# A change to a kernel

A Trainium2 kernel in raw Bass. Each change is traced through the code before it is run; then its result is given, and at the end why.

## The inputs

From the reference program:

~~~python
D_MODEL = 1024
BATCH = 1
SEQ = 128
DEPTH = 2
DEC_BATCH = 1
DEC_SEQ = 256
PAST_LEN = 128
GRID_W = 64
N_EVEN = (DEPTH + 1) // 2
N_ODD = DEPTH // 2
ROPE_THETA = 10000.0
Q_BLOCK = 128
EPS = 1e-6
DN_ALPHA = (2 * DEPTH) ** 0.25
DN_BETA = (8 * DEPTH) ** -0.25
H_A = 4
D_A = 64
H_B = 8
B_NOPE = 64
B_ROPE = 32
B_V = 64
B_QRANK = 256
B_KVRANK = 128
H_C = 8
G_C = 2
D_C = 64
H_D = 8
D_D = 64
NA_ROWS = 8
NA_COLS = 16
PEER_HEADS = 8
PEER_KEYS = 128
PEER_EXPERTS = PEER_KEYS * PEER_KEYS
PEER_DKEY = 256
PEER_TOPK = 16
PEER_CHUNK = 128
EVEN_SIZES = (H_A * 2 * D_A, H_A * 2 * D_A, H_A * 2 * D_A, B_QRANK, B_KVRANK, B_ROPE)
ODD_SIZES = (H_C * D_C, G_C * D_C, G_C * D_C, H_D * D_D, H_D * D_D, H_D * D_D)
EVEN_IN = 3 * H_A * 2 * D_A + B_QRANK + B_KVRANK + B_ROPE
ODD_IN = H_C * D_C + 2 * G_C * D_C + 3 * H_D * D_D
EVEN_MIX = H_A * 2 * D_A + H_B * B_V
ODD_MIX = H_C * D_C + H_D * D_D
kernel_name = 'hybrid_diffusion_prefix_step'
~~~

The reference program's inputs, by name, type and shape:

~~~text
x_prompt: float32 [1, 128, 1024]
x_sample: float32 [1, 256, 1024]
cache_a_k: float32 [1, 1, 128, 4, 2, 64]
cache_a_v: float32 [1, 1, 128, 4, 128]
cache_b_ckv: float32 [1, 1, 128, 128]
cache_b_kr: float32 [1, 1, 128, 32]
cache_c_k: float32 [1, 1, 128, 2, 64]
cache_c_v: float32 [1, 1, 128, 2, 64]
cache_d_k: float32 [1, 1, 128, 8, 64]
cache_d_v: float32 [1, 1, 128, 8, 64]
c: float32 [1, 1024]
c_ctx: float32 [1024]
w_mod: float32 [2, 1024, 6144]
b_mod: float32 [2, 6144]
ln1_g: float32 [2, 1024]
ln1_b: float32 [2, 1024]
ln2_g: float32 [2, 1024]
ln2_b: float32 [2, 1024]
ev_w_in: float32 [1, 1024, 1952]
ev_lam_q1: float32 [1, 64]
ev_lam_k1: float32 [1, 64]
ev_lam_q2: float32 [1, 64]
ev_lam_k2: float32 [1, 64]
ev_g_sub: float32 [1, 128]
ev_g_cq: float32 [1, 256]
ev_w_uq: float32 [1, 256, 768]
ev_g_ckv: float32 [1, 128]
ev_w_ukv: float32 [1, 128, 1024]
ev_w_out: float32 [1, 1024, 1024]
od_w_in: float32 [1, 1024, 2304]
od_g_qn: float32 [1, 64]
od_g_kn: float32 [1, 64]
od_rpb: float32 [1, 8, 15, 31]
od_w_out: float32 [1, 1024, 1024]
pk_w_q: float32 [2, 1024, 2048]
pk_k1: float32 [2, 128, 128]
pk_k2: float32 [2, 128, 128]
pk_u: float32 [2, 16384, 1024]
pk_v: float32 [2, 16384, 1024]
~~~

## The kernel

This version passes the check below. Parts that the changes do not touch are left out, as marked.

~~~python
from contextlib import ExitStack
import concourse.bass as bass
from concourse import mybir
F32 = mybir.dt.float32
U32 = mybir.dt.uint32
F32R = mybir.dt.float32r
F16 = mybir.dt.float16
ALU = mybir.AluOpType
ACT = mybir.ActivationFunctionType
AX = mybir.AxisListType
P = 128
D = 1024
KC = D // P
NT = 3
TOK = NT * P
LAYERS = 2
# ... lines 17 to 20 left out
RING = 4
HEADS = 8
TOPK = 16
KEYS = 128
STOK = TOK - P
# ... lines 26 to 30 left out
BUILT = 62
ROWS = 6
FULL = 4
# ... lines 34 to 39 stand in the diff
N_CQ, N_CKV, N_KR, N_AQ, N_AK, N_AV = 0, 256, 384, 512, 1024, 1536
MODS = LAYERS * 6 * KC
MOD_FIRST = 4
MOD_STAGES = {"mod_b": (4, 8), "mod_c": (12, 6), "mod_d": (18, 6)}
C_ID, C_IOTA, C_ONES, C_N = 0, 128, 256, 384
# ... lines 45 to 63 left out
SLAB = 44096
Q_G = SLAB - KEYS * STOK
# ... lines 66 to 75 left out
Q_ID = Q_EQ + 2048
# ... lines 77 to 91 left out
Q_IT = Q_IOE + KEYS // 2
Q_SW = Q_IT + 2 * STOK
Q_RING = Q_G - ROWS * D
# ... lines 95 to 107 stand in the diff
    **dict.fromkeys(("sc_ps", "p_ready", "pT_ready", "pT_ps", "o_ps", "o_ready", "mx"), [24, 24, 24, 24]),
    **dict.fromkeys(("rows_ps",), [2, 2, 2, 2]),
    **dict.fromkeys(("g_ps", "g_ready", "oh_ready", "e1_ready"), [PIECES, PIECES]),
    **dict.fromkeys(("gelu", "w_ready"), [128, 128]),
    **dict.fromkeys(("row_used",), [256, 256]),
    **dict.fromkeys(("hp_ps", "hp_ready"), [2, 2]),
    **dict.fromkeys(("p_rows", "p_dots", "p_gelu"), [1, 1]),
# ... lines 115 to 122 left out
def since(name, n):
    return sum(SIGNALS[name][:n])
def build(nc, a):
    ctx = ExitStack()
    with ctx:
        sems = {}
        def sem(name):
            if name not in sems:
                sems[name] = ctx.enter_context(nc.semaphore(name))
            return sems[name]
        def sb(name, n):
            return ctx.enter_context(nc.sbuf_tensor(name, [P, n], F32))
# ... lines 135 to 137 left out
        X = sb("x", 3 * D)
        def sbr(name, n):
            return ctx.enter_context(nc.sbuf_tensor(name, [P, n], F32R))
        def in_slab(name, first, n):
            return nc.alloc_sbuf_tensor_at(name, [P, n], F32R, offset=slab_at + 4 * first)
        ring_hi, ring_lo = (in_slab(name, S_HI + RING * 1024 * i, RING * 1024) for i, name in
                            enumerate(("ring_hi", "ring_lo")))
        x_hi, x_lo = (in_slab(name, S_HI + 2 * RING * 1024 + KC * TOK * i, KC * TOK) for i, name in
                      enumerate(("x_hi", "x_lo")))
        const = sb("const", C_N)
        rows = sb("rows", R_N)
# ... lines 149 to 154 stand in the diff
        mv = sb("mv", 6)
        rstd = sb("rstd", 3)
        nmean = sb("nmean", 3)
        nm = sb("nm", 24)
        nms = sb("nms", 24)
        rs = sb("rs", 24)
# ... lines 161 to 163 left out
        ss2 = sb("ss2", 32)
        ps = ctx.enter_context(nc.psum_tensor("ps", [P, 8, 512], F32))
# ... lines 166 to 169 left out
        ident = const[:, C_ID:C_ID + 128]
        iota = const[:, C_IOTA:C_IOTA + 128]
        ones = const[:, C_ONES:C_ONES + 128]
        Xv = X[:, :].rearrange("p (t d) -> p t d", t=NT)
# ... lines 174 to 176 left out
        def modulated(n, k, kn, t):
            if n % 2 == 0:
                return HF[:, k:kn, P * t:P * t + P]
            return HFS[:, k:kn, P * t - P:P * t] if t else HFP[:, k:kn, :]
        xh = x_hi[:, :].rearrange("p (k t) -> p k t", k=KC)
        xl = x_lo[:, :].rearrange("p (k t) -> p k t", k=KC)
        modv = mod[:, :].rearrange("p (c l j k) -> p l j k c", c=2, l=LAYERS, j=6)
        def gate_room(n):
            return ar(Q_GT if n % 2 else A_GT, 2 * D).rearrange("p (c d) -> p c d", c=2)
        def norm_room(n):
            return ar(Q_LN if n % 2 else A_LN, 2 * D)
# ... lines 188 to 191 left out
        def f32(x):
            return x.bitcast(F32)
# ... lines 194 to 202 left out
        OA = ar(Q_OA, 4 * OA_N).bitcast(F16).rearrange("p (b j e t) -> p b j e t", b=2, j=2, e=KEYS)
# ... lines 204 to 206 left out
        PR = ar(A_PR, 3 * 2304).rearrange("p (t n) -> p t n", t=NT)
# ... lines 208 to 211 left out
        CB = ar(A_CB, 256)
# ... lines 213 to 222 left out
        SC = ar(A_SC, 2 * TOK).rearrange("p (j t) -> p j t", j=2)
# ... lines 224 to 247 left out
        def split_turn(c):
            return split_turns[c]
# ... lines 250 to 262 left out
            return l * row_slot.count(row_slot[r]) + row_slot[:r + 1].count(row_slot[r])
        def loaded(pos):
# ... lines 265 to 275 stand in the diff
            return sem(f"slot_hi{pos}")
        def lo_done(pos):
            return sem(f"slot_lo{pos}")
        def used(pos):
            return sem(f"slot_used{pos}")
        COND = (0, 1, 1)
# ... lines 282 to 329 left out
        def _(sp):
            def load(c, src):
# ... lines 332 to 334 left out
                elif c - RING in raw:
                    sp.wait_ge(used(pos), turn_of(c - RING))
                else:
                    sp.wait_ge(lo_done(pos), split_turn(c - RING))
                sp.dma_start(slot[pos], src).then_inc(loaded(pos), 16)
# ... lines 340 to 342 left out
            def position_bias(n):
                r, h = n // HEADS, n % HEADS
                src = bass.AP(a["rpb"].tensor, (h * 15 + 7 - r) * 4096, [[64, 64], [4096, 4], [1, 64]])
                p0 = 64 * (r % 2)
                dst = BIAS[p0:p0 + 64, r // 2, h, :].rearrange("p (a c) -> p a c", a=4)
                sp.dma_start(dst, src).then_inc(sem("bias_in"), 16)
# ... lines 349 to 351 left out
            for l in range(LAYERS):
                stream(("in", l), a[f"w_in{l}"])
                for stage in (("mod_b", "mod_c"), ("mod_d",))[l]:
                    first, groups = MOD_STAGES[stage]
                    src = a["w_mod"][RING * first:RING * (first + groups)]
# ... lines 357 to 385 left out
        @block.gpsimd
        def _(pool):
# ... lines 388 to 393 stand in the diff
            pool.dma_start(uq_w[:, :].rearrange("p (k n) -> p k n", k=2),
                           a["w_uq"].rearrange("(k p) n -> p k n", p=P)).then_inc(sem("uw_in"), 16)
            pool.dma_start(ukv_w[:, :], a["w_ukv"]).then_inc(sem("uw_in"), 16)
            def store(dst, src, name):
                pool.dma_start(dst, src).then_inc(sem(name), 16)
            def low(c):
                pos = c % RING
                pool.wait_ge(hi_done(pos), split_turn(c))
                pool.tensor_tensor(slot_lo[pos], slot[pos], f32(slot_hi[pos]), ALU.subtract
                                   ).then_inc(lo_done(pos), 1)
            def split(first, last):
                for c in range(first, min(last, total)):
                    if c not in raw:
                        low(c)
            def ahead(stage, first=0, last=None):
                split(start[stage] + first + RING, start[stage] + (size[stage] if last is None else last) + RING)
            def features(n):
# ... lines 411 to 427 stand in the diff
                    last = max(i for i in range(r) if row_slot[i] == at)
                    pool.wait_ge(sem("row_used"), since("row_used", l) + last + 1)
# ... lines 430 to 445 left out
            for l in range(LAYERS):
# ... lines 447 to 476 left out
                for stage in (("mod_b", "mod_c"), ("mod_d",))[l]:
                    ahead(stage)
                pool.wait_ge(sem(f"state{l}"), 64)
                pool.wait_ge(sem("o_ready"), since("o_ready", n + 1) + 24)
                norm_rows(n)
                pool.dma_start(ktab[:, :].rearrange("p (j n) -> p j n", j=2),
# ... lines 483 to 501 stand in the diff
        def _(pe):
            mm = pe.matmul
            pe.wait_ge(sem("silu_ready"), 1)
            def parts(out, x, y, first, last, check=False):
                mm(out, x[0], y[0], start=first, stop=False, skip_group_check=check)
                mm(out, x[0], y[1], start=False, stop=False, skip_group_check=check)
                return mm(out, x[1], y[0], start=False, stop=last, skip_group_check=check)
            def turn(name, src, first_wait):
                for t in range(NT):
# ... lines 511 to 518 stand in the diff
                    r = slice(256 * (n // 2), 256 * (n // 2) + 256)
                    ins = mm(ps[32 * j:32 * j + 32, 6 + g % 2, r], cs[:, 32 * k:32 * k + 32], w[:, 256 * j:256 * j + 256],
                             start=(n % 2 == 0), stop=(n % 2 == 1))
# ... lines 522 to 528 left out
            for g in range(MOD_FIRST):
# ... lines 530 to 535 left out
                if g == 0:
                    pe.wait_ge(sem("const_in"), 16)
                    turn("h_turned", lambda t, c: Xv[:, t, c:c + P], lambda t: pe.wait_ge(sem("x_in"), 16))
# ... lines 539 to 542 left out
            def mod_chunk(stage, n):
# ... lines 544 to 548 left out
                mod_products(g, q, slot[c % RING]).then_inc(used(c % RING), 1)
# ... lines 550 to 553 left out
            def project(stage, width, columns, between=None):
                groups = (width + 511) // 512
                def share(g, q, t):
                    n = in_width(stage[1], g) if stage[0] == "in" else 512
                    pos = (start[stage] + 4 * g + q) % RING
                    r = slice(P * t, P * t + P)
                    for k in range(2):
                        w = slice(512 * k, 512 * k + n)
                        ins = parts(ps[:, t + 3 * (g % 2), 0:n], (xh[:, 2 * q + k, r], xl[:, 2 * q + k, r]),
                                    (slot_hi[pos][:, w], slot_lo[pos][:, w]), q == 0 and k == 0, q == 3 and k == 1)
                    return ins
                for g in range(groups):
                    c = start[stage] + 4 * g
# ... lines 567 to 573 stand in the diff
                                if q == 0:
                                    bank_free(t)
                                if g == 0 and q == 0:
                                    columns(t)
                                ins = share(g, q, t)
                            ins.then_inc(used((c + q) % RING), 1)
                    else:
                        for t in range(NT):
                            bank_free(t)
                            for q in range(4):
                                if t == 0:
                                    pe.wait_ge(lo_done((c + q) % RING), split_turn(c + q))
                                ins = share(g, q, t)
                                if t == NT - 1:
                                    ins.then_inc(used((c + q) % RING), 1)
# ... lines 589 to 592 left out
            def wait_h(n, t=NT - 1):
                pe.wait_ge(sem("xlo_dve"), since("xlo_dve", n) + t + 1)
                pe.wait_ge(sem("xlo_pool"), since("xlo_pool", n) + t + 1)
            def columns_of(c, out, first=0):
                pos = c % RING
                pe.wait_ge(lo_done(pos), split_turn(c))
# ... lines 599 to 602 left out
                ins.then_inc(used(pos), 1)
            def attention(l, g, mods=None):
                d, nq, nk, place, _ = group(l, g)
# ... lines 606 to 655 left out
            def latent():
# ... lines 657 to 662 left out
                for b in range(4):
                    src = PR[:, b, N_CKV:N_CKV + 128] if b < 3 else CB[:, 0:128]
# ... lines 665 to 719 left out
            def experts(l):
# ... lines 721 to 730 left out
                def hidden(b):
# ... lines 732 to 738 left out
                    ins.then_inc(used(c % RING), 1)
                def outer(b):
# ... lines 741 to 748 left out
                    ins.then_inc(used(c % RING), 1)
# ... lines 750 to 761 left out
                for b in range(SPILL, KEYS):
                    if b + 1 < KEYS:
                        hidden(b + 1)
                    m = b - KEYS + 4
# ... lines 766 to 768 left out
                        gate(2 * l + 1, m // 2, m % 2, 0)
                    outer(b)
# ... lines 771 to 777 stand in the diff
                        mod_chunk("mod_b", m)
                pe.wait_ge(sem("pr_evicted"), since("pr_evicted", l + 1))
# ... lines 780 to 798 left out
                def second_gate():
                    for q in range(2):
                        pe.wait_ge(sem("gt_evicted"), since("gt_evicted", n) + q + 1)
# ... lines 802 to 808 stand in the diff
                experts(l)
        @block.scalar
        def _(act):
            fn = act.activation
            act.wait_ge(sem("cT_in"), 16)
            csv = cs[:, :].rearrange("p (k r) -> p k r", k=KC)[:, :, 0:2]
            ctv = cT[:, :].rearrange("p (k c) -> p k c", k=KC)
            act.wait_ge(sem("pad_set"), 1)
            fn(csv, ctv, ACT.Exp, scale=-1.0).then_inc(sem("silu_exp"), 1)
            def mod_rows(g):
                if g >= 2:
                    act.wait_ge(sem("mod_turned"), g - 1)
                fn(MROW[:, g % 2, :], ps[:, 6 + g % 2, :], ACT.Copy).then_inc(sem("mod_rows"), 1)
# ... lines 822 to 825 left out
            fn(lam[:, 2:4], lam[:, 0:2], ACT.Exp).then_inc(sem("lam_exp"), 1)
            def high(c):
                pos = c % RING
                wait_loaded(act, c)
                fn(slot_hi[pos], slot[pos], ACT.Copy).then_inc(hi_done(pos), 1)
            def done(c):
                act.wait_ge(used(c % RING), turn_of(c))
                if c + RING < total and c + RING not in raw:
                    high(c + RING)
            def mod_done(stage, n):
# ... lines 836 to 858 stand in the diff
                   ).then_inc(sem("gt_evicted"), 1)
            def attention(l, g, mods=None):
                d, nq, nk, _, scale = group(l, g)
                for n in range(1, nq + nk, 2):
                    act.wait_ge(sem("qk_ps"), since("qk_ps", 2 * l + g) + n + 1)
                    if n < nq:
                        fn(QT[0:d, n, :], ps[0:d, 6 + n % 2, 0:TOK], ACT.Copy).then_inc(sem("qkT_act"), 1)
# ... lines 866 to 868 left out
                    else:
                        fn(KT[0:d, n - nq, :], ps[0:d, 6 + n % 2, :], ACT.Copy).then_inc(sem("qkT_act"), 1)
                biased = l == 1 and g == 1
                for n in range(PAIRS + 1):
                    if n < PAIRS:
                        for i in (2 * n, 2 * n + 1):
# ... lines 875 to 880 left out
                            src = SC[:, i % 2, 0:kn] if in_sb else ps[:, i % 2, 0:kn]
                            fn(PB[:, i % 2, 0:kn], src, ACT.Exp, bias=nms[:, i:i + 1], scale=1.0 if in_sb else scale,
                               accum_out=rs[:, i:i + 1]).then_inc(sem("p_ready"), 1)
                    if n:
                        for m in (2 * n - 2, 2 * n - 1):
# ... lines 886 to 890 left out
                            fn(PT[:, m % 2, 0:kn], ps[:, 2 + m % 2, 0:kn], ACT.Copy).then_inc(sem("pT_ready"), 1)
# ... lines 892 to 895 left out
            def root(dst, src, scale, wait, done, pieces=1):
                act.wait_ge(sem(wait), pieces)
                fn(dst, src, ACT.Sqrt, scale=scale, bias=epsc).then_inc(sem(done), 1)
            def queries(l):
                for q in range(2):
                    act.wait_ge(sem("hp_ps"), since("hp_ps", l) + q + 1)
                    fn(HP[:, 512 * q:512 * q + 512], ps[:, 4 + q, :], ACT.Copy).then_inc(sem("hp_ready"), 1)
                for c in range(17):
                    if c < 16:
                        g = start["q", l] + c
                        act.wait_ge(used(g % RING), turn_of(g))
                        if c >= 2:
                            act.wait_ge(sem("s_ps"), since("s_ps", l) + c - 1)
                        fn(ar(Q_QS, 2 * TOK)[:, TOK * (c % 2):TOK * (c % 2) + TOK], ps[:, 6 + c % 2, 0:TOK],
                           ACT.Copy).then_inc(sem("qs_ready"), 1)
# ... lines 911 to 918 left out
            def experts(l):
                at = {name: since(name, l) for name in ("g_ps",)}
                def gelu(b):
                    c = u_chunk(l, b)
                    act.wait_ge(used(c % RING), turn_of(c))
                    if GLS <= b < SPILL:
                        act.wait_ge(sem(f"gl_stored{b % GLS}"), 16 * ((SPILL // GLS - 1) * l + b // GLS))
                    if b >= SPILL:
                        c = start["uv", l] + 2 * SPILL - GLS + b - SPILL if b < SPILL + GLS else v_chunk(l, b - GLS)
                        act.wait_ge(used(c % RING), turn_of(c))
                    fn(GL[:, b % GLS, :], ps[:, 6 + b % 2, 0:STOK], ACT.Gelu).then_inc(sem("gelu"), 1)
# ... lines 930 to 936 left out
                def exponents(i, first, n):
                    act.wait_ge(sem("tv_ready"), since("tv_ready", l) + i + 1)
                    fn(ar(Q_TV + first, n), ar(Q_TV + first, n), ACT.Exp).then_inc(sem("tv_exp"), 1)
                for b in range(SPILL):
# ... lines 941 to 945 left out
                    if b == PLAIN - 1:
                        for q in range(3):
                            act.wait_ge(sem("pick_ps"), since("pick_ps", l) + q + 1)
                            fn(IT16[:, q, :] if q < 2 else SW, ps[:, 3 + q, 0:STOK], ACT.Copy,
                               scale=1.0 if q < 2 else G_SCALE).then_inc(sem("it_ready"), 1)
# ... lines 951 to 953 left out
                for b in range(SPILL, KEYS):
                    if b == SPILL:
                        gelu(b)
                    if b + 1 < KEYS:
                        gelu(b + 1)
                    if b == SPILL + 16:
                        act.wait_ge(sem("p_dots"), l + 1)
                        fn(WSEL, HSEL, ACT.Gelu).then_inc(sem("p_gelu"), 1)
# ... lines 962 to 968 stand in the diff
                act.wait_ge(sem("var"), since("var", n) + t + 1)
                fn(rstd[:, t:t + 1], mv[:, 2 * t + 1:2 * t + 2], ACT.Sqrt, bias=epsc).then_inc(sem("std"), 1)
            def normalize(n, t):
                deviation(n, t)
                act.wait_ge(sem("factors"), since("factors", n) + t + 1)
# ... lines 974 to 985 stand in the diff
                    if not last:
                        for q in range(4):
                            done(start["in", l] + 4 * g + q)
                    if l == 0 and g == 1:
                        root(ss2[:, 0:3], ss[:, 0:3], 1 / 256, "cq_ss", "cq_root")
                        root(ss2[:, 3:6], ss[:, 3:6], 1 / 128, "ckv_ss", "ckv_root")
                    for t in range(NT):
                        if last and t < NT - 1:
                            act.wait_ge(sem("rows_ps"), since("rows_ps", n) + t + 1)
                        elif last:
                            c = start["in", l] + 4 * g + 3
                            act.wait_ge(used(c % RING), turn_of(c))
# ... lines 998 to 1004 left out
                if l == 0:
                    for m in range(4):
                        mod_done("mod_b", m)
                    for k in range(2):
                        act.wait_ge(sem("c_ps"), k + 1)
                        fn(cqT[:, TOK * k:TOK * k + TOK], ps[:, k, 0:TOK], ACT.Copy).then_inc(sem("cT_ready"), 1)
                    act.wait_ge(sem("c_ps"), 3)
                    fn(ckvT[:, :], ps[:, 2, :], ACT.Copy).then_inc(sem("cT_ready"), 1)
# ... lines 1013 to 1020 left out
                    for b in range(4):
                        for q in range(2):
# ... lines 1023 to 1025 left out
                            fn(VR[:, b, 256 * q:256 * q + 256].rearrange("p (h n) -> p h n", h=4), kv[:, :, 1, :],
                               ACT.Copy).then_inc(sem("up_ready"), 1)
# ... lines 1028 to 1030 left out
                    for m in range(28, 32):
                        mod_done("mod_b", m)
                attention(l, 1, None if l else ("mod_c", 0))
# ... lines 1034 to 1040 stand in the diff
                for c in range(4):
# ... lines 1042 to 1057 stand in the diff
            def link(ins):
                linked[0] += 1
                ins.then_inc(sem("dve_link"), 1)
                dve.wait_ge(sem("dve_link"), linked[0])
            tt, ts, stt = dve.tensor_tensor, dve.tensor_scalar, dve.scalar_tensor_tensor
# ... lines 1063 to 1065 left out
            csv = cs[:, :].rearrange("p (k r) -> p k r", k=KC)[:, :, 0:2]
            ctv = cT[:, :].rearrange("p (k c) -> p k c", k=KC)
            link(ts(csv, csv, 1.0, None, ALU.add))
            link(dve.reciprocal(csv, csv))
            tt(csv, csv, ctv, ALU.mult).then_inc(sem("silu_ready"), 1)
# ... lines 1071 to 1077 stand in the diff
                link(tt(ar(A_TMP + 64 * j, 64), lq(2 * j), lq(2 * j + 1), ALU.mult))
            dve.tensor_reduce(lam[:, 0:2], ar(A_TMP, 128).rearrange("p (j n) -> p j n", j=2), AX.X, ALU.add
                              ).then_inc(sem("lam_dots"), 1)
            def mod_columns(g):
                dve.wait_ge(sem("mod_turned"), g + 1)
                mv3 = mod[:, :].rearrange("p (c m) -> p c m", c=2)
                tt(mv3[:, :, 4 * g:4 * g + 4], ps[:, 6 + g % 2, 0:8].rearrange("p (m c) -> p c m", c=2),
                   bmod[:, 4 * g:4 * g + 4].unsqueeze(1).to_broadcast([P, 2, 4]), ALU.add
                   ).then_inc(sem("mod_ready"), 1)
            for g in range(MOD_FIRST):
                mod_columns(g)
            dve.wait_ge(sem("lam_exp"), 1)
# ... lines 1090 to 1110 stand in the diff
                    tt(diag_room(n, c).rearrange("p (k n) -> p k n", k=KC),
                       ident.unsqueeze(1).to_broadcast([P, KC, P]),
                       modv[:, l, 3 * w + 2, :, c:c + 1].to_broadcast([P, KC, P]), ALU.mult
                       ).then_inc(sem("diag"), 1)
            def out_columns(l):
                for b in range(6):
# ... lines 1117 to 1127 stand in the diff
                def residual(t):
                    sampled = n % 2 == 0 or t > 0
                    if n % 2:
                        if t:
                            c = v_chunk(n // 2, KEYS - 1)
                            dve.wait_ge(used(c % RING), turn_of(c))
                    else:
                        c = start["out", n // 2]
                        if t == 0:
                            dve.wait_ge(used((c + 3) % RING), turn_of(c + 3))
                        if t < NT - 1:
                            dve.wait_ge(sem("rows_ps"), since("rows_ps", n + 1) + t + 1)
                        else:
                            dve.wait_ge(used((c + 7) % RING), turn_of(c + 7))
                    for q in range(2):
                        ins = tt(tmp[:, 512 * q:512 * q + 512],
                                 ps[:, t + 3 * q, :] if sampled else HP[:, 512 * q:512 * q + 512],
                                 gtv[:, COND[t], 512 * q:512 * q + 512], ALU.mult)
                    link(ins)
                    link(stt(Xv[:, t, :], Xv[:, t, :], ALPHA, tmp, ALU.mult, ALU.add))
                    for q in range(2):
                        ins = dve.bn_stats(stat[:, 12 * t + 6 * q:12 * t + 6 * q + 6], Xv[:, t, 512 * q:512 * q + 512])
                    link(ins)
                    dve.bn_aggr(mv[:, 2 * t:2 * t + 2], stat[:, 12 * t:12 * t + 12]).then_inc(sem("var"), 1)
                def factors(t):
                    dve.wait_ge(sem("std"), since("std", n) + t + 1)
                    link(dve.reciprocal(rstd[:, t:t + 1], rstd[:, t:t + 1]))
                    stt(nmean[:, t:t + 1], mv[:, 2 * t:2 * t + 1], -1.0, rstd[:, t:t + 1], ALU.mult, ALU.mult
                        ).then_inc(sem("factors"), 1)
                def gain(t):
                    dve.wait_ge(sem("centred"), since("centred", n) + t + 1)
                    tt(Xv[:, t, :], Xv[:, t, :], lnv[:, 0, :], ALU.mult).then_inc(sem("scaled"), 1)
# ... lines 1160 to 1173 stand in the diff
                def over(v):
                    return v.unsqueeze(1).to_broadcast([P, heads, v.shape[-1]])
                tt(tmp[:, :, 0:half], x[:, :, half:2 * half], over(sinv[:, 0:half]), ALU.mult)
                link(tt(tmp[:, :, half:2 * half], x[:, :, 0:half], over(sinv[:, half:2 * half]), ALU.mult))
                link(tt(x, x, over(cosv), ALU.mult))
                ins = tt(x, x, tmp, ALU.add)
                if done:
                    ins.then_inc(sem(done), 1)
# ... lines 1182 to 1185 left out
            def prep0():
                dve.wait_ge(sem("pr_evicted"), since("pr_evicted", 0) + 3)
                dve.wait_ge(sem("table_in"), 16)
                for at, w, off, r, name in ((N_CQ, 256, 0, R_CQ, "cq"), (N_CKV, 128, 3, R_CKV, "ckv")):
                    x = PR[:, :, at:at + w]
                    tmp = TMP[:, 0:3 * w].rearrange("p (t n) -> p t n", t=NT)
                    link(tt(tmp, x, x, ALU.mult))
                    dve.tensor_reduce(ss[:, off:off + 3], tmp, AX.X, ALU.add).then_inc(sem(f"{name}_ss"), 1)
# ... lines 1194 to 1205 left out
                for b in range(4):
                    src = PR[:, b, N_KR:N_KR + 32] if b < 3 else CB[:, 128:160]
# ... lines 1208 to 1212 left out
            def prep1():
# ... lines 1214 to 1216 left out
                tmp = TMP[:, 0:1920].rearrange("p (t h n) -> p t h n", t=NT, h=10)
                sv = ss[:, 0:30].rearrange("p (t h) -> p t h", t=NT)
                link(tt(tmp, x, x, ALU.mult))
                dve.tensor_reduce(sv, tmp, AX.X, ALU.add).then_inc(sem("c_ss"), 1)
# ... lines 1221 to 1236 left out
            def squares(t):
                if t == 0:
                    dve.wait_ge(sem("o_ready"), since("o_ready", 0) + 24)
                tmp = TMP[:, 0:512].rearrange("p (h n) -> p h n", h=4)
# ... lines 1241 to 1244 left out
                dve.tensor_reduce(ss[:, 4 * t:4 * t + 4], tmp, AX.X, ALU.add).then_inc(sem("sub_ss"), 1)
# ... lines 1246 to 1253 left out
            def attention(l, g, mods=None):
                d, nq, nk, _, scale = group(l, g)
# ... lines 1256 to 1270 left out
                for n in range(PAIRS + 2):
# ... lines 1272 to 1287 left out
                    if n >= 2:
# ... lines 1289 to 1293 left out
                        for m in (2 * n - 4, 2 * n - 3):
# ... lines 1295 to 1298 left out
                            dst, src = out_rows(l, t, c0, dv), ps[:, 4 + m % 2, off:off + dv]
                            if l == 0 and g == 0 and j % 2:
                                dve.wait_ge(sem("o_ready"), since("o_ready", 2 * l + g) + m)
                                stt(dst, src, rr[:, m:m + 1], dst, ALU.mult, ALU.add).then_inc(sem("o_ready"), 1)
                            else:
                                ts(dst, src, rr[:, m:m + 1], None, ALU.mult).then_inc(sem("o_ready"), 1)
# ... lines 1305 to 1313 left out
            def retrieve(l):
# ... lines 1315 to 1348 left out
                def winners(first, last):
# ... lines 1350 to 1358 left out
                    tt(Tf[:, m], Tf[:, m], ss[:, m].unsqueeze(2).to_broadcast([P, HEADS * (last - first), TOPK]),
                       ALU.subtract).then_inc(sem("tv_ready"), 1)
# ... lines 1361 to 1387 left out
                first, second = ar(Q_ID, P), ar(Q_ID + NT * P, P)
# ... lines 1389 to 1397 left out
            def experts(l):
# ... lines 1399 to 1402 left out
                def one_hots(p):
# ... lines 1404 to 1408 left out
                    high, low = OA[:, p % 2, 0], OA[:, p % 2, 1]
                    tt(low, over(0), IOT[:, :, :], ALU.is_equal).then_inc(sem("e1_ready"), 1)
# ... lines 1411 to 1414 left out
                    tt(low, low, over(3), ALU.mult).then_inc(sem("oh_ready"), 1)
                def product(b):
# ... lines 1417 to 1421 left out
                    stt(w, w, 1.0 / G_SCALE, G[:, b, :], ALU.mult, ALU.mult).then_inc(sem("w_ready"), 1)
# ... lines 1423 to 1431 left out
                def accumulate(k):
                    row_in(P + k)
                    x = row[row_slot[P + k]]
                    if k:
                        dve.wait_ge(sem("row_used"), at["row_used"] + P + k)
                        stt(HP, x, WSEL[:, k:k + 1], HP, ALU.mult, ALU.add).then_inc(sem("row_used"), 1)
                    else:
                        ts(HP, x, WSEL[:, 0:1], None, ALU.mult).then_inc(sem("row_used"), 1)
# ... lines 1440 to 1465 left out
                        sums += 1
                dve.wait_ge(sem("row_used"), at["row_used"] + 2 * P)
# ... lines 1468 to 1473 stand in the diff
                attention(l, 0, ("mod_d", 0) if l else ("mod_b", 4))
# ... lines 1475 to 1483 stand in the diff
def kernel(**inputs):
    import numpy as np
# ... lines 1486 to 1488 left out
    g = {k: np.asarray(v) for k, v in inputs.items()}
    f = np.float32
    def columns(w, n):
        w = w.reshape(8, 128, n // 128, 128)
        return np.ascontiguousarray(w.transpose(2, 1, 0, 3)).reshape(n // 128, 128, 1024)
# ... lines 1494 to 1523 left out
    arrays = {
        "x": np.concatenate([g["x_prompt"][0], g["x_sample"][0]]),
        "const": const,
        "cT": np.stack([g["c_ctx"], g["c"][0]]).reshape(2, 8, 128).transpose(2, 1, 0).reshape(128, 16),
        "b_mod": g["b_mod"].reshape(96, 128).T,
        "table": table,
        "lam": np.concatenate([g["ev_lam_q1"][0], g["ev_lam_k1"][0], g["ev_lam_q2"][0], g["ev_lam_k2"][0]]),
# ... lines 1531 to 1536 stand in the diff
        "w_q": np.stack([columns(g["pk_w_q"][l], 2048) for l in range(2)]),
        "u": g["pk_u"].reshape(2, 128, 128, 8, 128).transpose(0, 2, 4, 3, 1).reshape(2, 128, 128, 1024),
        "u_rows": g["pk_u"].reshape(32768, 1024),
        "v": g["pk_v"].reshape(2, 128, 128, 1024).transpose(0, 2, 1, 3),
        "keys": np.stack([g["pk_k1"].transpose(0, 2, 1), g["pk_k2"].transpose(0, 2, 1)], 2),
# ... lines 1542 to 1569 left out
~~~

## The check

Each version is built for the chip and then run in the instruction-level simulator with its race detector on. The run must end, and the outputs must be finite and agree with the reference within bounds. A version can fail by a data race, a semaphore race, a deadlock, NaN or inf, wrong values, a read of memory that it has not written, or a refusal by the build. The simulator fills memory that was never written with NaN and refuses most reads of bytes that still belong to an earlier tile.

## Change 1, to the kernel above

~~~diff
--- before.py
+++ after.py
@@ -34,6 +34,7 @@
 EARLY_DOTS = 0
 MIDDLE_DOTS = 84
 GLS = 4
+XLO = 5
 G_SCALE = 16384.0
 IN_W = (2048, 2304)
 NARROW = 416
@@ -95,13 +96,13 @@
 assert Q_SW + STOK <= Q_RING + FULL * D and Q_ROWS <= Q_RING
 A_MOD = A_KT - 16 * 1024
 A_GT, A_LN, A_DIAG, A_WORK = A_QT, A_KT, A_P, A_QT + 2 * D
-Q_GT, Q_LN, Q_DIAG, Q_WORK = Q_G, Q_G + 2 * D, Q_G + 4 * D, Q_G + 5 * D
+Q_LN, Q_GT, Q_DIAG, Q_WORK = Q_G, Q_G + 2 * D, Q_G + 4 * D, Q_G + 5 * D
 SIGNALS = {
     **dict.fromkeys(("h_turned",), [6, 6, 6, 6]),
     **dict.fromkeys(("diag",), [2, 2, 2, 2]),
     **dict.fromkeys(("gt_ps", "gt_evicted"), [4, 4, 4, 4]),
-    **dict.fromkeys(("h_act", "xhi_act", "xlo_dve", "xlo_pool"), [3, 3, 3, 3]),
-    **dict.fromkeys(("var", "std", "factors", "centred", "scaled"), [3, 3, 3, 3]),
+    **dict.fromkeys(("h_act", "h_dve", "xhi_act", "xlo_dve", "xlo_pool"), [3, 3, 3, 3]),
+    **dict.fromkeys(("var", "std", "factors", "centred"), [3, 3, 3, 3]),
     **dict.fromkeys(("qk_ps",), [8, 16, 5, 8]),
     **dict.fromkeys(("qkT_dve",), [4, 8, 3, 4]),
     **dict.fromkeys(("qkT_act",), [4, 8, 2, 4]),
@@ -149,6 +150,7 @@
         mod = sb("mod", MODS * 2)
         bmod = sb("bmod", MODS)
         cT = sb("cT", 16)
+        lncol = sb("lncol", 64)
         cs = sb("cs", KC * 32)
         pick = sb("pick", 2)
         stat = sb("stat", 3 * 12)
@@ -265,11 +267,11 @@
             return sem(f"slot_loaded{pos}")
         def wait_loaded(engine, c):
             engine.wait_ge(loaded(c % RING), 16 * turn_of(c))
-        def wait_x(engine, n, t):
+        def wait_y(engine, t):
             if t < NT - 1:
-                engine.wait_ge(sem(f"x_ready{n}"), t + 1)
+                engine.wait_ge(sem("y_ready"), t + 1)
             else:
-                engine.wait_ge(sem("x_last"), n)
+                engine.wait_ge(sem("y_last"), 1)
         def first_mod(n):
             return ar(A_MOD + 1024 * n, 1024)
         def hi_done(pos):
@@ -388,6 +390,7 @@
             pool.dma_start(cT[:, :], a["cT"]).then_inc(sem("cT_in"), 16)
             pool.dma_start(const[:, :], a["const"]).then_inc(sem("const_in"), 16)
             pool.dma_start(bmod[:, :], a["b_mod"]).then_inc(sem("small_in"), 16)
+            pool.dma_start(lncol[:, :], a["lncol"]).then_inc(sem("small_in"), 16)
             pool.dma_start(rows[:, :], a["rows"].partition_broadcast(P)).then_inc(sem("small_in"), 16)
             pool.dma_start(ar(A_TMP + 256, 256), a["lam"].partition_broadcast(P)).then_inc(sem("small_in"), 16)
             pool.dma_start(Xv, a["x"].rearrange("(t p) d -> p t d", p=P)).then_inc(sem("x_in"), 16)
@@ -411,17 +414,17 @@
                 for t in range(NT):
                     pool.wait_ge(sem("xhi_act"), since("xhi_act", n) + t + 1)
                     r = slice(P * t, P * t + P)
-                    pool.tensor_tensor(xl[:, 4:8, r], modulated(n, 4, 8, t), f32(xh[:, 4:8, r]), ALU.subtract
+                    pool.tensor_tensor(xl[:, XLO:, r], modulated(n, XLO, KC, t), f32(xh[:, XLO:, r]), ALU.subtract
                                        ).then_inc(sem("xlo_pool"), 1)
                     if n == 0 and t == 0:
                         low(1)
             def norm_rows(n):
                 pool.dma_start(norm_room(n), a["ln"][n:n + 1, :].rearrange("a n -> (a n)").partition_broadcast(P)
                                ).then_inc(sem("ln_in"), 16)
-            def norm_bias(n, t):
-                pool.wait_ge(sem("scaled"), since("scaled", n) + t + 1)
-                pool.tensor_tensor(Xv[:, t, :], Xv[:, t, :], norm_room(n)[:, D:2 * D], ALU.add
-                                   ).then_inc(sem(f"x_ready{n + 1}"), 1)
+            def last_bias(t):
+                pool.wait_ge(sem("scaled"), t + 1)
+                pool.tensor_tensor(Xv[:, t, :], Xv[:, t, :], norm_room(3)[:, D:2 * D], ALU.add
+                                   ).then_inc(sem("y_ready"), 1)
             def gather(l, r):
                 at = row_slot[r]
                 if at in row_slot[:r]:
@@ -483,19 +486,16 @@
                                a["keys"][l]).then_inc(sem("keys_in"), 16)
                 ahead(("out", l), 0, 4)
                 first = start["q", l]
-                norm_bias(n, 0)
                 low(first)
-                norm_bias(n, 1)
-                low(first + 1)
                 features(n + 1)
-                low(first + 2)
-                low(first + 3)
+                for c in range(first + 1, first + RING):
+                    low(c)
                 ahead(("q", l))
                 experts(l)
-                for t in range(NT - 1):
-                    norm_bias(n + 1, t)
+            for t in range(NT - 1):
+                last_bias(t)
             for t in range(NT):
-                wait_x(pool, 2 * LAYERS, t)
+                wait_y(pool, t)
                 store(a["y"][P * t:P * t + P, :], Xv[:, t, :], "y_out")
             pool.wait_ge(sem("y_out"), 16 * NT)
         @block.tensor
@@ -511,8 +511,10 @@
                     first_wait(t)
                     for q in range(2):
                         for k in range(4):
-                            ins = pe.transpose(ps[:, 2 * t + q, P * k:P * k + P], src(t, P * (4 * q + k)), ident)
+                            ins = pe.transpose(ps[:, t + 3 * q, P * k:P * k + P], src(t, P * (4 * q + k)), ident)
                         ins.then_inc(sem(name), 1)
+            def wait_centred(n, t):
+                pe.wait_ge(sem("centred"), since("centred", n) + t + 1)
             def mod_products(g, n, w):
                 for j in range(4):
                     k = 4 * (n % 2) + j
@@ -567,7 +569,18 @@
                     def bank_free(t):
                         if g >= 2:
                             pe.wait_ge(sem("pr_evicted"), since("pr_evicted", stage[1]) + NT * (g - 2) + t + 1)
-                    if g < groups - 1:
+                    if g == 0 and stage[0] == "in":
+                        for tiles in ((0, 1), (2,)):
+                            for q in range(4):
+                                if tiles[0] == 0:
+                                    pe.wait_ge(lo_done((c + q) % RING), split_turn(c + q))
+                                for t in tiles:
+                                    if q == 0:
+                                        columns(t)
+                                    ins = share(g, q, t)
+                                if t == NT - 1:
+                                    ins.then_inc(used((c + q) % RING), 1)
+                    elif g < groups - 1:
                         for q in range(4):
                             pe.wait_ge(lo_done((c + q) % RING), split_turn(c + q))
                             for t in range(NT):
@@ -771,7 +784,7 @@
             for l in range(LAYERS):
                 n = 2 * l
                 if l:
-                    turn("h_turned", lambda t, c: Xv[:, t, c:c + P], lambda t: wait_x(pe, n, t))
+                    turn("h_turned", lambda t, c: Xv[:, t, c:c + P], lambda t: wait_centred(n - 1, t))
                 project(("in", l), IN_W[l], lambda t: wait_h(n, t))
                 if l == 0:
                     for m in range(4):
@@ -802,7 +815,7 @@
                         gate(n, 1, q, 6 + q)
                 project(("out", l), D, lambda t: pe.wait_ge(sem("oT_ready"), since("oT_ready", l) + 2 * t + 2),
                         second_gate)
-                turn("h_turned", lambda t, c: Xv[:, t, c:c + P], lambda t: wait_x(pe, n + 1, t))
+                turn("h_turned", lambda t, c: Xv[:, t, c:c + P], lambda t: wait_centred(n, t))
                 wait_h(n + 1)
                 prompt_rows(l)
                 retrieve(l)
@@ -836,23 +849,23 @@
                 done(start[stage] + n)
                 if n % 4 == 3:
                     mod_rows(MOD_STAGES[stage][0] + n // 4)
-            def features(n):
-                l, w = n // 2, n % 2
+            def wait_features(n):
                 act.wait_ge(sem("mod_ready"), (4, 12, 16, 24)[n])
                 if n:
+                    act.wait_ge(sem("combined"), n)
                     act.wait_ge(sem(f"state{(n - 1) // 2}"), 64)
-                for t in range(NT):
-                    r = slice(P * t, P * t + P)
-                    act.wait_ge(sem("h_turned"), since("h_turned", n) + 2 * t + 2)
-                    for k in range(4):
-                        ins = fn(modulated(n, 4 + k, 5 + k, t)[:, 0, :], ps[:, 2 * t + 1, P * k:P * k + P], ACT.Identity,
-                                 scale=modv[:, l, 3 * w + 1, 4 + k, COND[t]:COND[t] + 1],
-                                 bias=modv[:, l, 3 * w, 4 + k, COND[t]:COND[t] + 1])
-                    ins.then_inc(sem("h_act"), 1)
-                    act.wait_ge(sem("h_act"), since("h_act", n) + t + 1)
-                    fn(xh[:, 4:8, r], modulated(n, 4, 8, t), ACT.Copy).then_inc(sem("xhi_act"), 1)
-                    if n == 0 and t == 0:
-                        high(1)
+            def feature_half(n, t):
+                l, w = n // 2, n % 2
+                act.wait_ge(sem("h_turned"), since("h_turned", n) + 2 * t + 2)
+                for k in range(4, KC):
+                    ins = fn(modulated(n, k, k + 1, t)[:, 0, :], ps[:, t + 3, P * k - 512:P * k - 512 + P], ACT.Identity,
+                             scale=modv[:, l, 3 * w + 1, k, COND[t]:COND[t] + 1],
+                             bias=modv[:, l, 3 * w, k, COND[t]:COND[t] + 1])
+                ins.then_inc(sem("h_act"), 1)
+            def feature_high(n, t):
+                act.wait_ge(sem("h_act"), since("h_act", n) + t + 1)
+                act.wait_ge(sem("h_dve"), since("h_dve", n) + t + 1)
+                fn(xh[:, :, P * t:P * t + P], modulated(n, 0, KC, t), ACT.Copy).then_inc(sem("xhi_act"), 1)
             def gate_row(n, m, bank):
                 act.wait_ge(sem("gt_ps"), since("gt_ps", n) + m + 1)
                 fn(gate_room(n)[:, m // 2, 512 * (m % 2):512 * (m % 2) + 512], ps[:, bank, :], ACT.Copy
@@ -962,7 +975,7 @@
                     m = b - KEYS + 4
                     if m >= 0:
                         gate_row(2 * l + 1, m, 0)
-                for c in range(start["uv", l] + 2 * KEYS - RING, start["uv", l] + 2 * KEYS):
+                for c in range(start["uv", l] + 2 * KEYS - RING, start["uv", l] + 2 * KEYS - 2):
                     done(c)
             epsc = lam[:, 5:6]
             def deviation(n, t):
@@ -974,12 +987,18 @@
                 fn(Xv[:, t, :], Xv[:, t, :], ACT.Identity, scale=rstd[:, t:t + 1], bias=nmean[:, t:t + 1]
                    ).then_inc(sem("centred"), 1)
             high(0)
+            wait_features(0)
+            feature_half(0, 0)
+            feature_half(0, 1)
+            feature_high(0, 0)
+            high(1)
+            feature_high(0, 1)
+            feature_half(0, 2)
+            feature_high(0, 2)
+            high(2)
+            high(3)
             for l in range(LAYERS):
                 n = 2 * l
-                features(n)
-                if l == 0:
-                    high(2)
-                    high(3)
                 for g in range((IN_W[l] + 511) // 512):
                     w = in_width(l, g)
                     last = g == (IN_W[l] + 511) // 512 - 1
@@ -1034,7 +1053,7 @@
                 for b in range(6):
                     act.wait_ge(sem("o_turned"), since("o_turned", l) + b + 1)
                     t, q = b // 2, b % 2
-                    fn(xh[:, 4 * q:4 * q + 4, P * t:P * t + P], ps[:, b, :].rearrange("p (k n) -> p k n", k=4),
+                    fn(xh[:, 4 * q:4 * q + 4, P * t:P * t + P], ps[:, t + 3 * q, :].rearrange("p (k n) -> p k n", k=4),
                        ACT.Copy).then_inc(sem("oT_hi"), 1)
                 for m in range(2):
                     gate_row(n, m, 6 + m)
@@ -1042,16 +1061,37 @@
                     done(start["out", l] + c)
                 for m in range(2):
                     gate_row(n, 2 + m, 6 + m)
-                for t in range(NT):
-                    if t == NT - 1:
-                        for c in range(4, 8):
-                            done(start["out", l] + c)
-                    normalize(n, t)
-                features(n + 1)
+                normalize(n, 0)
+                normalize(n, 1)
+                wait_features(n + 1)
+                feature_half(n + 1, 0)
+                done(start["out", l] + 4)
+                normalize(n, 2)
+                feature_half(n + 1, 1)
+                feature_high(n + 1, 0)
+                feature_high(n + 1, 1)
+                feature_half(n + 1, 2)
+                feature_high(n + 1, 2)
+                for c in range(5, 8):
+                    done(start["out", l] + c)
                 queries(l)
                 experts(l)
-                for t in range(NT):
-                    normalize(n + 1, t)
+                normalize(n + 1, 0)
+                if l == 0:
+                    done(start["uv", l] + 2 * KEYS - 2)
+                    wait_features(n + 2)
+                    feature_half(n + 2, 0)
+                    done(start["uv", l] + 2 * KEYS - 1)
+                    normalize(n + 1, 1)
+                    feature_high(n + 2, 0)
+                    feature_half(n + 2, 1)
+                    normalize(n + 1, 2)
+                    feature_high(n + 2, 1)
+                    feature_half(n + 2, 2)
+                    feature_high(n + 2, 2)
+                else:
+                    normalize(n + 1, 1)
+                    normalize(n + 1, 2)
         @block.vector
         def _(dve):
             linked = [0]
@@ -1071,7 +1111,7 @@
             dve.wait_ge(sem("const_in"), 16)
             dve.tensor_reduce(pick[:, :], ident.rearrange("p (j r) -> p r j", j=4)[:, 0:2, :], AX.X, ALU.add
                               ).then_inc(sem("pick_set"), 1)
-            dve.wait_ge(sem("small_in"), 48)
+            dve.wait_ge(sem("small_in"), 64)
             for at in range(KC, MODS, 3 * KC):
                 link(ts(bmod[:, at:at + KC], bmod[:, at:at + KC], 1.0, None, ALU.add))
             for j in range(2):
@@ -1090,21 +1130,49 @@
             link(tt(lam[:, 4:5], lam[:, 3:4], lam[:, 2:3], ALU.subtract))
             link(ts(lam[:, 4:5], lam[:, 4:5], -LAM_INIT, None, ALU.add))
             link(ts(rows[:, R_SUB:R_SUB + 128], rows[:, R_SUB:R_SUB + 128], 1.0 - LAM_INIT, None, ALU.mult))
+            def combined(n):
+                l, w = n // 2, n % 2
+                g, b = (lncol[:, 16 * (n - 1) + 8 * i:16 * (n - 1) + 8 * i + 8].unsqueeze(2).to_broadcast([P, KC, 2])
+                        for i in range(2))
+                scale, shift = modv[:, l, 3 * w + 1], modv[:, l, 3 * w]
+                tmp = ss2[:, 0:2 * KC].rearrange("p (k c) -> p k c", k=KC)
+                link(tt(tmp, scale, b, ALU.mult))
+                link(tt(shift, shift, tmp, ALU.add))
+                tt(scale, scale, g, ALU.mult).then_inc(sem("combined"), 1)
+                dve.wait_ge(sem("combined"), n)
             def features(n):
                 l, w = n // 2, n % 2
                 dve.wait_ge(sem("mod_ready"), (4, 12, 16, 24)[n])
                 if n:
                     dve.wait_ge(sem(f"state{(n - 1) // 2}"), 64)
-                for t in range(NT):
-                    r = slice(P * t, P * t + P)
+                def half(t):
                     dve.wait_ge(sem("h_turned"), since("h_turned", n) + 2 * t + 1)
                     for k in range(4):
-                        ins = ts(modulated(n, k, k + 1, t)[:, 0, :], ps[:, 2 * t, P * k:P * k + P],
+                        ins = ts(modulated(n, k, k + 1, t)[:, 0, :], ps[:, t, P * k:P * k + P],
                                  modv[:, l, 3 * w + 1, k, COND[t]:COND[t] + 1],
                                  modv[:, l, 3 * w, k, COND[t]:COND[t] + 1], ALU.mult, ALU.add)
-                    link(ins)
-                    link(dve.tensor_copy(xh[:, 0:4, r], modulated(n, 0, 4, t)))
-                    tt(xl[:, 0:4, r], modulated(n, 0, 4, t), f32(xh[:, 0:4, r]), ALU.subtract).then_inc(sem("xlo_dve"), 1)
+                    ins.then_inc(sem("h_dve"), 1)
+                def low(t):
+                    r = slice(P * t, P * t + P)
+                    dve.wait_ge(sem("xhi_act"), since("xhi_act", n) + t + 1)
+                    tt(xl[:, 0:XLO, r], modulated(n, 0, XLO, t), f32(xh[:, 0:XLO, r]), ALU.subtract
+                       ).then_inc(sem("xlo_dve"), 1)
+                half(0)
+                half(1)
+                low(0)
+                half(2)
+                low(1)
+                low(2)
+            def affine(n):
+                lnv = norm_room(n).rearrange("p (j d) -> p j d", j=2)
+                dve.wait_ge(sem("ln_in"), 16 * (n + 1))
+                dve.wait_ge(sem("h_turned"), since("h_turned", n + 2))
+                for t in range(NT):
+                    ins = tt(Xv[:, t, :], Xv[:, t, :], lnv[:, 0, :], ALU.mult)
+                link(ins)
+                for t in range(NT):
+                    ins = tt(Xv[:, t, :], Xv[:, t, :], lnv[:, 1, :], ALU.add)
+                link(ins)
             def diagonals(n):
                 l, w = n // 2, n % 2
                 for c in range(2):
@@ -1117,11 +1185,10 @@
                     dve.wait_ge(sem("oT_hi"), since("oT_hi", l) + b + 1)
                     t, q = b // 2, b % 2
                     r = slice(P * t, P * t + P)
-                    tt(xl[:, 4 * q:4 * q + 4, r], ps[:, b, :].rearrange("p (k n) -> p k n", k=4),
+                    tt(xl[:, 4 * q:4 * q + 4, r], ps[:, t + 3 * q, :].rearrange("p (k n) -> p k n", k=4),
                        f32(xh[:, 4 * q:4 * q + 4, r]), ALU.subtract).then_inc(sem("oT_ready"), 1)
             def norm(n):
                 dve.wait_ge(sem("gt_evicted"), since("gt_evicted", n) + 4)
-                dve.wait_ge(sem("ln_in"), 16 * (n + 1))
                 gtv = gate_room(n)
                 tmp = work_room(n)
                 lnv = norm_room(n).rearrange("p (j d) -> p j d", j=2)
@@ -1160,14 +1227,20 @@
                 residual(0)
                 factors(0)
                 residual(1)
-                gain(0)
-                factors(1)
-                residual(2)
-                gain(1)
-                factors(2)
-                gain(2)
-                dve.wait_ge(sem("scaled"), since("scaled", n) + NT)
-                tt(Xv[:, 2, :], Xv[:, 2, :], lnv[:, 1, :], ALU.add).then_inc(sem("x_last"), 1)
+                if n < 3:
+                    factors(1)
+                    residual(2)
+                    factors(2)
+                else:
+                    dve.wait_ge(sem("ln_in"), 16 * (n + 1))
+                    gain(0)
+                    factors(1)
+                    residual(2)
+                    gain(1)
+                    factors(2)
+                    gain(2)
+                    dve.wait_ge(sem("scaled"), NT)
+                    tt(Xv[:, 2, :], Xv[:, 2, :], lnv[:, 1, :], ALU.add).then_inc(sem("y_last"), 1)
             TMP = ar(A_TMP, 2048)
             def rope(x, heads, half, cosv, sinv, done=None):
                 tmp = TMP[:, 0:heads * 2 * half].rearrange("p (h n) -> p h n", h=heads)
@@ -1468,6 +1541,8 @@
             for l in range(LAYERS):
                 n = 2 * l
                 features(n)
+                if l:
+                    affine(n - 1)
                 (prep0 if l == 0 else prep1)()
                 if l == 0:
                     mod_columns(4)
@@ -1475,9 +1550,12 @@
                 attention(l, 1, None if l else ("mod_c", 0))
                 dve.wait_ge(sem("mod_ready"), 24 if l else 18)
                 diagonals(n)
+                for m in ((1, 2), (3,))[l]:
+                    combined(m)
                 out_columns(l)
                 norm(n)
                 features(n + 1)
+                affine(n)
                 retrieve(l)
                 experts(l)
                 norm(n + 1)
@@ -1531,6 +1609,8 @@
         "rows": np.concatenate([g["ev_g_sub"][0], g["ev_g_cq"][0], g["ev_g_ckv"][0], g["od_g_qn"][0],
                                 g["od_g_kn"][0]]),
         "ln": np.stack([np.concatenate([g[f"ln{w}_g"][l], g[f"ln{w}_b"][l]]) for l in range(2) for w in (1, 2)]),
+        "lncol": np.stack([g[f"ln{w}_{v}"][l] for l in range(2) for w in (1, 2) for v in "gb"]
+                          ).reshape(8, 8, 128).transpose(2, 0, 1).reshape(128, 64),
         "w_mod": np.concatenate([quarters(g["w_mod"][l]) for l in range(2)]),
         "w_in0": wide(np.roll(np.pad(g["ev_w_in"][0], ((0, 0), (0, 96))), 512, axis=1)), "w_in1": wide(g["od_w_in"][0][:, odd]),
         "w_out0": wide(g["ev_w_out"][0]), "w_out1": wide(g["od_w_out"][0]),
~~~

### Trace

1. The hunks in order.
- `XLO = 5` is added, moving the split of `xl` between Vector and Pool.
- `Q_LN` and `Q_GT` swap places inside the `Q_G` area.
- `SIGNALS` gains `h_dve` at 3 per stage and loses `scaled`.
- A new SBUF tensor `lncol` [P,64] appears, and `wait_x` becomes `wait_y`.
- Pool loads `lncol`, does the low half from `XLO` up, and keeps only the last norm's bias.
- PE transposes land in bank `t + 3*q`. `wait_centred` gates those of `h_turned` after the first. Group 0 of "in" runs tiles (0,1), then (2).
- ACT splits `features` into `wait_features`, `feature_half` and `feature_high`, interleaved with `normalize` and `done`.
- Vector waits for `small_in` 64. It gains `combined`, `half`/`low` and `affine`, and a shorter `norm` for n < 3.
- The host adds array `lncol`.

2. `lncol`: who writes it, and does the wait cover it? Pool now has four `small_in` DMAs (bmod, lncol, rows, lam), 4*16 = 64, and Vector waits for 64. Only the full total is awaited, so partial completions cannot pass it. The host makes 2*2*2 = 8 vectors of 1024, reshaped (8,8,128) and transposed to (128,8,8), giving 64 columns. Slice `16*(n-1)+8*i` picks g and b of norm n-1, since norms 0, 1, 2 serve features 1, 2, 3. The column content is right. Growth is 256 bytes per partition.

3. The folded affine. The new scale is scale*g and the shift is shift + scale*b. `combined` links the product, then the shift sum, then multiplies the scale. Since the two linked steps finish before the scale is overwritten, its old value is read first. `combined` counts 1, 2 for l=0 and 3 for l=1. ACT waits `combined >= n`, with n = 1, 2, 3. `mod_ready` is at 18 before l=0's calls, which covers the 12 and 16 that features 1 and 2 require. That closes.

4. Transpose banks. Transposing tile t writes banks t and t+3. In the even case `residual(t)` reads `ps[:, t + 3 * q, :]`, the same two. `centred` for t follows `factors(t)`, which follows `residual(t)` on Vector, so PE's write is after that read. Vector `half(t)` reads bank t and ACT reads bank t+3, which are different banks, so the two readers do not meet. `out_columns` and ACT's `oT_hi` loop both use `t + 3*q` with t=b//2 and q=b%2, matching the order of `turn`'s increments.

5. "in" group 0. For tiles (0,1), each q waits `lo_done`, and at q=0 `columns(0)` and `columns(1)` run. For tile 2, `columns(2)` waits for this stage's third `xlo_dve` and third `xlo_pool`. `used` rises once per q, only at t=2, so the per-slot count is unchanged. Bank t is overwritten only after `xlo_dve` for t, which follows `half(t)`. Group 1 starts in bank 3 after `wait_h` for t=2, by which time ACT has read banks 3 to 5.

6. Can `feature_high(n+1, 0)` write `xh` while the out projection still reads it? It waits for `h_act`, whose instruction waited for `h_turned` of that stage. PE issued those transposes after the projection, and the Trainium skill (TensorE: Matmul & The Clock Gate) says matmuls start and complete in program order. The old reads are finished.

7. Does the new ACT order around the out projection cycle with Vector? ACT: `normalize(n,0)`, `normalize(n,1)`, `feature_half(n+1,0)`, `done(out+4)`, `normalize(n,2)`, then `feature_half(n+1,1)` and `feature_high(n+1,0)`. Vector: `norm(n)` through `factors(2)`, then `features(n+1)`. All three `std` increments precede the first wait on `h_dve`. Vector can therefore leave `norm(n)` and reach `half(0)`. No cycle for n=0.

8. The same question at the end of l=0, with n=0. ACT issues:
- `normalize(1,0)`, then `done(...-2)`, `wait_features(2)`, `feature_half(2,0)`, `done(...-1)`;
- `normalize(1,1)`;
- `feature_high(2,0)`;
- `feature_half(2,1)`, and only then `normalize(1,2)`.

`feature_high(2,0)` has `act.wait_ge(sem("h_dve"), since("h_dve", n) + t + 1)` = 6 + 0 + 1 = 7.

9. Who raises `h_dve` to 7? Its only increment is in Vector's `half(t)`: `ins.then_inc(sem("h_dve"), 1)`. Features 0 and 1 bring it to 6. The seventh is `half(0)` of `features(2)`, called at the top of the l=1 iteration, after `norm(n + 1)` = `norm(1)` of l=0 has been issued in full on the same engine.

10. What does `norm(1)` need? Since n < 3 it runs `residual(0)`, `factors(0)`, `residual(1)`, `factors(1)`, `residual(2)`, `factors(2)`. The last begins `dve.wait_ge(sem("std"), since("std", n) + t + 1)` = 3 + 2 + 1 = 6. `std` is raised by `deviation(n, t)`, called in `normalize`. Norm 0 gave 3, and `normalize(1,0)` and `normalize(1,1)` give 5. The sixth is `normalize(1,2)`, which stands behind `feature_high(2,0)` in ACT's queue.

11. Could either engine pass its wait? The Trainium skill's PSUM page says ScalarE and VectorE queues are strict FIFO. ACT holds at `h_dve >= 7`, with 6. Vector holds at `std >= 6`, with 5. Neither increment has another source: `h_dve` is new and all its uses stand in the diff, and the printed ACT order has no earlier call for tile 2. PE then waits for `centred` of tile 2, and Pool for `xhi_act` of stage 2. The cycle is closed on every schedule.

12. Remaining places. `affine(n)` waits for all `h_turned` of its stage before overwriting X, and the ACT writes to X precede through `centred`. It also keeps `norm_room(n)` live until after `features(n+1)`. Whether another engine writes A_KT or Q_G in that span depends on offsets in omitted lines, so no claim is made. The final `y` path is consistent: `scaled` counts 1 to 3 for norm 3 alone, Pool gives `y_ready` 1 and 2, and Vector waits 3 and gives `y_last`.

13. Weighing. The room overlap is only possible and cannot be decided from the printed lines. The ACT/Vector cycle between `feature_high(2,0)` and `factors(2)` of norm 1 is certain, at the end of layer 0. The forecast is that the run stops there with every engine waiting.

Verdict before the run: it deadlocks (chance of passing: 3 in 100).

### Result

The version deadlocked.

~~~text
DeadlockException: Deadlock detected!
simulate(): machine quiescent with 33 timeline(s) still parked — deadlock:
  core 0 I-1029: parked on SemWait { wait: SyncWait { sync_type: semaphore, id: 108, ant_name: Some("slot_lo0"), wait_mode: sem_ge_imm, wait_value: Some(12), wait_reg: None }, receive_overhead_ns: 0 }
  core 0 I-14745: parked on SemWait { wait: SyncWait { sync_type: semaphore, id: 208, ant_name: Some("h_dve"), wait_mode: sem_ge_imm, wait_value: Some(7), wait_reg: None }, receive_overhead_ns: 8 }
  core 0 I-18194: parked on SemWait { wait: SyncWait { sync_type: semaphore, id: 218, ant_name: Some("std"), wait_mode: sem_ge_imm, wait_value: Some(6), wait_reg: None }, receive_overhead_ns: 7 }
[cut]
~~~

## Trying a fix

Steps 8 to 11 found it: h_dve at 7 (I-14745) is ACT's feature_high(2, 0), std at 6 (I-18194) is Vector's factors(2) of norm 1. slot_lo0 at 12 is likely downstream; the rest is cut. normalize(n + 1, 2) must precede feature_high.

~~~diff
--- before.py
+++ after.py
@@ -1084,7 +1084,7 @@
                     done(start["uv", l] + 2 * KEYS - 1)
                     normalize(n + 1, 1)
+                    normalize(n + 1, 2)
                     feature_high(n + 2, 0)
                     feature_half(n + 2, 1)
-                    normalize(n + 1, 2)
                     feature_high(n + 2, 1)
                     feature_half(n + 2, 2)
~~~

ACT now gives the sixth std before it asks for h_dve 7, so Vector can leave norm(1) and reach half(0). normalize(1, 2) needs only var and factors, which Vector raises without h_dve. No count and no space changes, and the layer 0 middle already has this order. The remaining risk lies beyond the old stop: affine(1) keeps norm_room(1) live into layer 1, where left-out offsets decide whether something overwrites it. Chance of passing: 80 in 100.

The patched version passed the check.

The pass confirms that the cycle is gone and that no second fault shows behind it in the simulator; the patched version was not run on a chip. The patch cures the fault by order alone and keeps every wait. It gives up no overlap of `feature_high(2, 0)` with Vector's part of norm 1: the `h_dve` count of 7 comes from `half(0)`, which Vector issues only after all of `norm(1)`. It does put `feature_half(2, 1)` behind `normalize(1, 2)`, which the cycle did not require. The middle of each layer needs no mending.

## Why change 1 failed

An engine that works in order must issue what another engine needs to reach a piece of work before it waits for that work, unless something else supplies it. The Trainium skill's PSUM page gives the queue rule for ScalarE and VectorE; the order of calls is in the code. Before the change, ACT ran `normalize` for all three tiles before the next `features`, and had no `h_dve` to wait for. A chip would hang too: the two waits depend on each other on every schedule.

The trace in hindsight. The forecast of a deadlock was right, and steps 8 to 11 decided it. Step 7's order for the out projection also holds, since `normalize(n, 2)` precedes `feature_high(n + 1, 0)` there. Step 12 left the span of `norm_room` open because offsets are left out. The patched version keeps `affine` and the swapped `Q_LN` and `Q_GT` unchanged, so its pass settles that doubt for the simulator only.

To carry over. When a change interleaves one stage's tail with the next stage's head on one engine, check for each wait that is new, or that now stands before work it used to follow, whether the increment it needs lies, directly or through other engines, behind a wait for something this engine issues only later; compare the exact counts per tile.
